# A change to a kernel

A Trainium2 kernel in Tile. Each change is traced through the code before it is run; then its result is given, and at the end why.

## The inputs

From the reference program:

~~~python
D_MODEL = 2048
BATCH = 1
SEQ = 256
DEPTH = 1
CTX_LEN = 256
GRID_W = 64
HEAD_DIM = D_MODEL // 16
N_HEADS_A = 8
N_KV_A = 2
GQA_GROUP = N_HEADS_A // N_KV_A
WINDOW = 128
BLOCK = 128
N_HEADS_B = 8
NB_ROWS = 8
NB_COLS = 16
D_FF = ((8 * D_MODEL // 3 + 255) // 256) * 256
CONV_W = 3
ROPE_BASE = 10000.0
EPS = 1e-6
NEG_INF = -1e30
W_QA = N_HEADS_A * HEAD_DIM
W_KA = N_KV_A * HEAD_DIM
W_B = N_HEADS_B * HEAD_DIM
SPLIT_WIDTHS = (W_QA, W_KA, W_KA, W_B, W_B, W_B, D_MODEL, D_MODEL)
SPLIT_POINTS = tuple(sum(SPLIT_WIDTHS[:i + 1]) for i in range(len(SPLIT_WIDTHS) - 1))
D_IN = sum(SPLIT_WIDTHS)
kernel_name = 'hybrid_dit_window_gqa_natten_convffn'
_drawn_inputs = setup_inputs
def setup_inputs(seed: int = 0) -> dict:
    key = jax.random.key(seed)
    ks = jax.random.split(key, 20)
    def nrm(k, shape, scale):
        return jax.random.normal(k, shape, jnp.float32) * scale
    def gain(k):
        return 1.0 + nrm(k, (DEPTH, D_MODEL), 0.05)
    return {
        'x': nrm(ks[0], (BATCH, SEQ, D_MODEL), 1.0),
        'c': nrm(ks[1], (BATCH, D_MODEL), 1.0),
        'ctx': nrm(ks[2], (BATCH, CTX_LEN, D_MODEL), 1.0),
        'c_ctx': nrm(ks[3], (D_MODEL,), 1.0),
        'w_mod': nrm(ks[4], (DEPTH, D_MODEL, 6 * D_MODEL), D_MODEL ** -0.5),
        'b_mod': nrm(ks[5], (DEPTH, 6 * D_MODEL), 0.01),
        'g_attn_pre': gain(ks[6]),
        'g_attn_post': gain(ks[7]),
        'g_ffn_pre': gain(ks[8]),
        'g_ffn_post': gain(ks[9]),
        'w_in': nrm(ks[10], (DEPTH, D_MODEL, D_IN), D_MODEL ** -0.5),
        'sink_a': nrm(ks[11], (DEPTH, N_HEADS_A), 1.0),
        'rpb_b': nrm(ks[12], (DEPTH, N_HEADS_B, 2 * NB_ROWS - 1, 2 * NB_COLS - 1), 0.5),
        'w_br_a': nrm(ks[13], (DEPTH, W_QA, D_MODEL), W_QA ** -0.5),
        'w_br_b': nrm(ks[14], (DEPTH, W_B, D_MODEL), W_B ** -0.5),
        'w_o': nrm(ks[15], (DEPTH, D_MODEL, D_MODEL), D_MODEL ** -0.5),
        'w_up': nrm(ks[16], (DEPTH, D_MODEL, 2 * D_FF), D_MODEL ** -0.5),
        'conv_w': nrm(ks[17], (DEPTH, CONV_W, 2 * D_FF), CONV_W ** -0.5),
        'conv_b': nrm(ks[18], (DEPTH, 2 * D_FF), 0.01),
        'w_down': nrm(ks[19], (DEPTH, D_FF, D_MODEL), D_FF ** -0.5),
    }
def setup_inputs(seed=0):
    import zlib
    import numpy as np
    out = dict(_drawn_inputs(seed))
    spreads = {}
    factors = {'b_mod': 2.933, 'sink_a': 8.0, 'conv_b': 8.0}
    for name, (base, spread) in spreads.items():
        noise = np.random.default_rng([zlib.crc32(name.encode()), seed]).standard_normal(out[name].shape)
        drawn = base * np.exp(spread * noise) if base else spread * noise
        out[name] = jnp.asarray(drawn.astype(out[name].dtype))
    for name, factor in factors.items():
        out[name] = (out[name] * factor).astype(out[name].dtype)
    return out
~~~

## The kernel

This version passes the check below. Parts that the changes do not touch are left out, as marked.

~~~python
from contextlib import ExitStack
import numpy as np
import concourse.bass as bass
import concourse.tile as tile
from concourse import mybir
from concourse._compat import with_exitstack
from concourse.masks import make_identity
F32 = mybir.dt.float32
F32R = mybir.dt.float32r
AF = mybir.ActivationFunctionType
ALU = mybir.AluOpType
P = 128
D = 2048
KT = D // P
S = 256
L = 256
T2 = S + L
HD = 128
NHA, NKVA, NHB = 8, 2, 8
GRP = NHA // NKVA
DFF = 5632
FT = DFF // P
NMOD = 96
EPS = 1e-6
NEG = -1e30
SCALE = HD ** -0.5
C_BMOD = 0
# ... lines 28 to 31 left out
C_CW = 160
C_CB = C_CW + 3 * 2 * FT
C_SINK = C_CB + 2 * FT
NCOL = C_SINK + NHA
B_V = 0
B_Q = 10
B_BR = B_Q + 16
B_WO = B_BR + 48
B_UP = B_WO + 16
B_DN = B_UP + 88
NBLK = B_DN + 44
NK1 = 6
NK2 = NKVA + NHB - NK1
ND = 4
SW = (KT - ND) * P // 4
KW = (NKVA + NHB) * P
@with_exitstack
def layer_kernel(ctx, tc, xc, xt, ccol, crow, wm_sc, wm_sd, wm_sh, wm_b, cols, wk, wkt, ws, rope, mask_a, bias_b, out):
    nc = tc.nc
    sync = nc.sync
    cp = ctx.enter_context(tc.tile_pool(name="cp", bufs=1))
    wp = ctx.enter_context(tc.tile_pool(name="wp", bufs=2))
    up = ctx.enter_context(tc.tile_pool(name="up", bufs=2))
    ps = ctx.enter_context(tc.tile_pool(name="ps", bufs=1, space=bass.MemoryType.PSUM))
    def acc(name):
        return ps.tile([P, 512], F32, tag="a", bufs=6, name=name)
    def bank(name):
        return ps.tile([P, 512], F32, tag="b", bufs=2, name=name)
    col = cp.tile([P, NCOL], F32, name="col")
    cc = cp.tile([P, KT, 32], F32, name="cc")
    ident = cp.tile([P, P], F32, name="ident")
    modx = cp.tile([P, 64], F32, name="modx")
    gcol = cp.tile([P, 2, KT], F32, name="gcol")
    bgc = cp.tile([P, KT], F32, name="bgc")
    eps = cp.tile([P, 1], F32, name="eps")
    nc.gpsimd.memset(cc, 0.0)
    nc.gpsimd.memset(eps, EPS)
    make_identity(nc, ident)
    sel = cp.tile([P, 2], F32, name="sel")
    nc.vector.tensor_reduce(
        out=sel[:], in_=ident[:].rearrange("p (j w) -> p w j", j=4)[:, 0:2, :], axis=mybir.AxisListType.X, op=ALU.add)
    c2 = col[:, C_CW : C_CW + 2 * KT].rearrange("p (k v) -> p k v", v=2)
    cp.tile([P, 80], F32, name="rim")
    nc.scalar.dma_start(out=c2, in_=ccol)
    nc.scalar.activation(cc[:, :, 0:2], c2, AF.Silu)
    x1d = tc.dram_tile([P, 2, D], F32, name="x1d")
    sild = tc.dram_tile([2 * KT, P], F32, name="sild")
    ggd = tc.dram_tile([2, KT, P], F32, name="ggd")
# ... lines 80 to 82 left out
    def raw_block(src, shape=(P, 2048), parts=1):
        nraw[0] += 1
        r = wp.tile([P, 2048], F32, tag="raw", bufs=4, name=f"raw{nraw[0]}")
        n = int(np.prod(shape[1:]))
        v = r[:, :n]
        for q in range(0, n, n // parts):
            w = slice(q, q + n // parts) if parts > 1 else slice(None)
            sync.dma_start(out=v[:, w] if len(shape) == 2 else v.rearrange("p (a b) -> p a b", a=shape[1]), in_=src[:, w] if parts > 1 else src)
        return v
    def split(hi, lo, src, after=None):
        with ExitStack() as es:
            if after:
                es.enter_context(tc.issue_after(after[0]))
            a_ = nc.scalar.activation(hi, src, AF.Copy)
        with ExitStack() as es:
            if after:
                es.enter_context(tc.issue_after(after[1]))
            v_ = nc.vector.tensor_tensor(out=lo, in0=src, in1=hi, op=ALU.subtract)
        return a_.ins, v_.ins
    def halves(r, off, pool=None, after=None):
        n = r.shape[-1]
        b = 1 if pool else 2
        h, lo = (
            (pool or wp).tile([P, 2048 + 128], F32R, tag=f"w{q}", bufs=b, name=f"w{q}{nraw[0]}")[:, off : off + 2048]
            for q in "hl")
        for q in (slice(0, n // 2), slice(n // 2, n)):
            last[:] = split(h[:, q], lo[:, q], r[:, q], after)
        return h, lo
    srcs = [(wk[k, :, : NK1 * P], (P, NK1 * P)) for k in range(2)]
    srcs += [(wk[2 * g : 2 * g + 2, :, : NK1 * P].rearrange("k p n -> p k n"), (P, 2, NK1 * P)) for g in range(1, 8)]
    b0 = len(srcs)
    srcs += [(ws[i], (P, 2048)) for i in range(NBLK)]
    raws, parts, nblk, place, queue, last = {}, {q: None for q in range(b0)}, [b0], {}, {}, []
    def load_to(i):
        for q in range(min(i, len(srcs) - 1) + 1):
            if q not in raws:
                raws[q] = raw_block(*srcs[q])
    def split_to(i):
        load_to(i)
        for q in range(min(i, len(srcs) - 1) + 1):
            if q not in parts:
                parts[q] = halves(raws[q], 8 if q - b0 < B_Q else 0, place.get(q), queue.get(q))
    def block(ahead=2, split=True):
        i = nblk[0]
        nblk[0] += 1
        split_to(i + 1 if split else i)
        load_to(i + ahead)
        return parts[i]
    def mm2(pt, wh, wl, act, k0, n, kk0, first, last, step=P, off=0):
        for i in range(n):
            a = act[:, kk0 + i]
            w = slice((k0 + i) * step + off, (k0 + i) * step + off + P)
            nc.tensor.matmul(pt[:, :], wh[:, w], a, start=first and i == 0, stop=False, skip_group_check=True)
            nc.tensor.matmul(pt[:, :S], wl[:, w], a[:, 0], start=False, stop=last and i == n - 1, skip_group_check=True)
    def add_halves(out_, pt, nm):
        t = up.tile([P, S], F32, tag="half", bufs=2, name=f"half_{nm}")
        a_ = nc.scalar.activation(t[:], pt[:, S:], AF.Copy)
        v_ = nc.vector.tensor_tensor(out=out_, in0=pt[:, :S], in1=t[:], op=ALU.add)
        return a_.ins, v_.ins
    def rstd_of(pt, dst):
        nc.scalar.activation(dst, pt, AF.Sqrt, scale=1.0 / D, bias=eps[:, 0:1])
        nc.vector.reciprocal(dst, dst)
    held, mod_end = [], [48]
    def load_mod():
        if nmod[0] + len(held) < mod_end[0]:
            held.append(raw_block(wm_b[nmod[0] + len(held)]))
    def mods(n, row, ahead=1):
        for _ in range(min(n, mod_end[0] - nmod[0])):
            if not held:
                load_mod()
            r = held.pop(0)
            j = nmod[0]
            nmod[0] += 1
            if ahead:
                load_mod()
            nc.vector.scalar_tensor_tensor(
                out=r, in0=r, scalar=1.0, in1=row, op0=ALU.mult, op1=ALU.mult, accum_out=modx[:, j : j + 1])
    def silu_row(pool, tag="crb", bufs=1, v=0, like=F32):
        r = pool.tile([P, D + (0 if like == F32 else 128)], like, tag=tag, bufs=bufs, name=f"crb{v}_{nmod[0]}")
        r = r if like == F32 else r[:, :D].bitcast(F32)
        sync.dma_start(out=r, in_=sild[v * KT : v * KT + KT].rearrange("a b -> (a b)").partition_broadcast(P))
        return r
    def warm_sqrt(src, nm):
        t = up.tile([P, 1], F32, tag="warm", bufs=1, name=f"warm_{nm}")
        nc.scalar.activation(t[:], src, AF.Sqrt)
    def gain_cols(i, j0, g0, pool):
        g = pool.tile([P, 120], F32, tag="gr", bufs=1, name=f"gr{i}")[:, :KT]
        nc.vector.tensor_tensor(
            out=g, in0=modx[:, j0 : j0 + KT], in1=col[:, C_BMOD + 32 + j0 : C_BMOD + 32 + j0 + KT], op=ALU.add)
        nc.vector.tensor_tensor(out=g, in0=g, in1=col[:, g0 : g0 + KT], op=ALU.mult)
        return g
    def gain_dram(i, g):
        pt = bank(f"ptg{i}")
        nc.tensor.transpose(pt[:KT, :P], g, ident[:])
        e = up.tile([P, P], F32, tag="half", bufs=2, name=f"ge{i}")
        nc.scalar.activation(e[:KT, :], pt[:KT, :P], AF.Copy)
        sync.dma_start(out=ggd[i], in_=e[:KT, :])
    def gain_row(i, dst):
        sync.dma_start(out=dst, in_=ggd[i].rearrange("a b -> (a b)").partition_broadcast(P))
    def keep_busy(n, nm):
        pt = bank(f"busy_{nm}")
        for _ in range(n):
            nc.tensor.matmul(pt[:, :P], ident[:], ident[:], start=True, stop=True)
    zs = ExitStack()
    with ExitStack() as mx:
        hp = mx.enter_context(tc.tile_pool(name="hp", bufs=1))
        hx = hp.tile([P, KT, 2, S], F32R, name="hx")
        with ExitStack() as at:
            ap = at.enter_context(tc.tile_pool(name="ap", bufs=1, side="right"))
            kT = ap.tile([P, NKVA + NHB, T2], F32, name="kT")
            ones = kT[:, 0, :P]
            nc.gpsimd.memset(ones, 1.0)
            def rope_of(t, which, nm):
                tr = up.tile([P, S], F32, tag="half", bufs=2, name=f"tr_{nm}")
                for a, b in ((0, 64), (64, 0)):
                    nc.scalar.activation(tr[a : a + 64, :], t[b : b + 64, :], AF.Copy)
                nc.vector.tensor_tensor(out=t, in0=t, in1=rp[:, 2 * which], op=ALU.mult)
                nc.vector.tensor_tensor(out=tr[:], in0=tr[:], in1=rp[:, 2 * which + 1], op=ALU.mult)
                nc.vector.tensor_tensor(out=t, in0=t, in1=tr[:], op=ALU.add)
            kv = at.enter_context(ExitStack())
            hcp = kv.enter_context(tc.tile_pool(name="hcp", bufs=1))
            hc = hcp.tile([P, KT, 2, L], F32R, name="hc")
            shc = hcp.tile([P, 2, KT], F32, name="shc")
            hh = (hx, hc)
            st = kv.enter_context(ExitStack())
            sp = st.enter_context(tc.tile_pool(name="sp", bufs=1, side="right"))
            xn = sp.tile([P, KT, T2], F32, name="xn")
            ssq = sp.tile([P, T2], F32, tag="ssq", bufs=1, name="ssq")
            Gc = sp.tile([P, KT, 2], F32, name="Gc")
            sh0 = sp.tile([P, ND, 2], F32, name="sh0")
            rsc = {}
            def load_sc(k):
                if k < KT:
                    rsc[k] = raw_block(wm_sc[k], parts=1 if k else 2)
            def load_xn(k, n=2):
                if k < KT:
                    sync.dma_start(out=xn[:, k : k + n], in_=xc[:, k : k + n])
            load_sc(0)
            load_to(0)
            load_xn(0, 1)
            sync.dma_start(out=col[:, :C_CW], in_=cols[:, :C_CW])
            load_sc(1)
            load_xn(1, 1)
            load_to(1)
            nc.vector.scalar_tensor_tensor(
                out=bgc[:], in0=col[:, C_BMOD + KT : C_BMOD + 2 * KT], scalar=1.0,
                in1=col[:, C_GPRE1 : C_GPRE1 + KT], op0=ALU.add, op1=ALU.mult)
            def narrow(k, n):
                pm = bank(f"pm{k}")
                for t in range(n):
                    for q in range(KT):
                        j = q % 4
                        nc.tensor.matmul(
                            pm[32 * j : 32 * j + 32, t * P : t * P + P], cc[:, q, :], rsc[k + t][:, q * P : q * P + P],
                            start=q < 4, stop=q >= KT - 4, skip_group_check=True)
                return pm
            def evacuated(k, n, pm):
                ev = up.tile([P, 2 * P], F32, tag="half", bufs=2, name=f"ev{k}")
                e_ = nc.scalar.activation(ev[:, : n * P], pm[:, : n * P], AF.Copy)
                if k == 0:
                    queue[0] = (e_.ins, e_.ins)
                return ev
            def scale_of(k, n, ev):
                pt = bank(f"ptm{k}")
                for t in range(n):
                    nc.tensor.matmul(pt[:, 2 * t : 2 * t + 2], ev[:, t * P : t * P + P], sel[:], start=True, stop=True)
                for t in range(n):
                    nc.vector.tensor_scalar(
                        out=Gc[:, k + t, :], in0=pt[:, 2 * t : 2 * t + 2], scalar1=col[:, C_GPRE1 + k + t : C_GPRE1 + k + t + 1],
                        scalar2=bgc[:, k + t : k + t + 1], op0=ALU.mult, op1=ALU.add)
                for t in range(k, k + n):
                    for v in range(2):
                        h_, x_, g_ = hh[v][:, t], xn[:, t, v * S : v * S + S], Gc[:, t, v : v + 1]
                        a_ = nc.scalar.activation(h_[:, 0], x_, AF.Copy, scale=g_)
                        v_ = nc.vector.scalar_tensor_tensor(
                            out=h_[:, 1], in0=x_, scalar=g_, in1=h_[:, 0], op0=ALU.mult, op1=ALU.subtract)
                return a_.ins, v_.ins
            def squares(k, after):
                sq = sp.tile([P, 2, T2], F32, tag="sq", bufs=2, name=f"sq{k}")
                with tc.issue_after(after):
                    nc.scalar.activation(sq[:], xn[:, k : k + 2], AF.Square)
                if k:
                    nc.vector.tensor_tensor(out=sq[:, 0], in0=sq[:, 0], in1=sq[:, 1], op=ALU.add)
                    nc.vector.tensor_tensor(out=ssq[:], in0=ssq[:], in1=sq[:, 0], op=ALU.add)
                else:
                    nc.vector.tensor_tensor(out=ssq[:], in0=sq[:, 0], in1=sq[:, 1], op=ALU.add)
            ru = {}
            def load_unit(u):
                if u < KT + KT // 2:
                    ru[u] = sp.tile([P, 2, T2], F32, tag="sq", bufs=2, name=f"ru{u}").rearrange("p a b -> p (a b)")
                    k = 2 * (u - KT)
                    sync.dma_start(
                        out=ru[u].rearrange("p (a b) -> p a b", a=2),
                        in_=wk[k : k + 2, :, NK1 * P :].rearrange("k p n -> p k n"))
            def unit(u):
                if u < KT:
                    n, raw = NK1 * P, raws[u if u < 2 else 1 + u // 2]
                    o = u % 2 * n if u > 1 else 0
                else:
                    n, raw, o = 2 * NK2 * P, ru.pop(u), 0
                h = wp.tile([P, 2048 + 128], F32R, tag="wh", bufs=2, name=f"ku{u}")
                step = 2 * P if u == 0 else n
                for q in range(0, n, step):
                    split(h[:, q : q + step], h[:, n + q : n + q + step], raw[:, o + q : o + q + step], queue.get(u))
                return h[:, :n], h[:, n : 2 * n]
            shrow, rsd, ndot = [], {}, [0]
            junk = kT[:, NK1:].rearrange("p a b -> p (a b)")
            def load_sd(t):
                if t < ND:
                    rsd[t] = sp.tile([P, D], F32, tag="sd", bufs=1, name=f"sd{t}")
                    sync.dma_start(out=rsd[t], in_=wm_sd[t])
            def dot(after=None):
                t, v = divmod(ndot[0], 2)
                ndot[0] += 1
                with ExitStack() as es:
                    if after:
                        es.enter_context(tc.issue_after(after))
                    nc.vector.scalar_tensor_tensor(
                        out=rsd[t][:] if v else junk, in0=rsd[t][:], scalar=1.0, in1=shrow[v], op0=ALU.mult, op1=ALU.mult,
                        accum_out=sh0[:, t, v : v + 1])
                if v:
                    nc.vector.tensor_scalar(
                        out=shc[:, :, t], in0=sh0[:, t], scalar1=col[:, C_BMOD + t : C_BMOD + t + 1], scalar2=None, op0=ALU.add)
                    load_sd(t + 1)
            def keys(pk, wh, wl, o, k):
                w = slice(o, o + P)
                for a, wt in ((0, wh), (1, wh), (0, wl)):
                    for v in range(2):
                        nc.tensor.matmul(
                            pk[:, v * S : v * S + S], wt[:, w], hh[v][:, k, a],
                            start=k == 0 and a == 0 and wt is wh and v == 0, stop=k == KT - 1 and wt is wl,
                            skip_group_check=True)
            order = st.enter_context(ExitStack())
# ... lines 316 to 323 left out
            for k in range(KT):
# ... lines 325 to 334 left out
                if k == 2:
                    cr = sp.tile([P, D], F32, tag="sd", bufs=1, name="cr")[: 2 * KT, :P]
# ... lines 337 to 351 left out
                for i in range(NK1):
# ... lines 353 to 368 left out
                    if k == KT - 2 and i == 3:
                        pss = bank("pss")
                        nc.tensor.matmul(pss[:], ones, ssq[:], start=True, stop=True)
                        rs = sp.tile([P, T2], F32, tag="ssq", bufs=1, name="rs")
# ... lines 373 to 375 left out
            def whole(k):
                for v in range(2):
                    h_, x_, s_ = hh[v][:, k], xn[:, k, v * S : v * S + S], shc[:, v, k : k + 1]
                    nc.scalar.activation(h_[:, 0], x_, AF.Identity, bias=s_)
                    nc.vector.scalar_tensor_tensor(
                        out=h_[:, 1], in0=x_, scalar=s_, in1=h_[:, 0], op0=ALU.add, op1=ALU.subtract)
# ... lines 382 to 384 left out
            for k in range(KT):
# ... lines 386 to 411 left out
                for i in range(k % 4 == 1, NK2):
                    keys(pk[i], *units[KT + k // 2], (k % 2) * NK2 * P + i * P, k)
                    if k == KT - 2 and i < 2:
# ... lines 415 to 417 left out
                        ev = up.tile([P, 2 * P], F32, tag="half", bufs=2, name=f"evsh{i}")
# ... lines 419 to 429 left out
                    if k == KT - 1 and i == 2:
                        pt = bank("ptsd")
                        nc.tensor.transpose(pt[: 2 * KT, :P], shc[:].rearrange("p a b -> p (a b)"), ident[:])
                        ev = up.tile([P, 2 * P], F32, tag="half", bufs=2, name="evsd")
# ... lines 434 to 442 left out
            vp = at.enter_context(tc.tile_pool(name="vp", bufs=1, side="right"))
            vv = vp.tile([P, 4, 1280], F32, name="vv")
            cbp = kv.enter_context(tc.tile_pool(name="cbp", bufs=1))
            rp = vp.tile([P, 4, S], F32, name="rp")
            sync.dma_start(out=rp, in_=rope)
            shr = []
            for v in range(2):
                shr.append(cbp.tile([P, D], F32, tag="row", bufs=2, name=f"shr{v}"))
                sync.dma_start(out=shr[v], in_=shd[v].partition_broadcast(P))
            junk = cbp.tile([P, D], F32, name="junk")
            kb = cbp.tile([P, NKVA + NHB, 2], F32, name="kb")
# ... lines 454 to 456 left out
            def key_bias(i):
                for v in range(2):
                    o_ = slice(v * S, v * S + S)
                    nc.scalar.activation(kT[:, i, o_], kT[:, i, o_], AF.Identity, bias=kb[:, i, v : v + 1])
# ... lines 461 to 499 left out
            bzp = at.enter_context(tc.tile_pool(name="bzp", bufs=1, side="right"))
            bz = bzp.tile([P, 7, S], F32, name="bz")
            sync.dma_start(out=bz[:, 0:2], in_=mask_a)
            nc.gpsimd.memset(bz[:, 6], 0.0)
            gq = mx.enter_context(tc.tile_pool(name="gq", bufs=2))
            sgs, gpool = {}, [gq]
            op = mx.enter_context(tc.tile_pool(name="op", bufs=1))
            ob = op.tile([P, 2 * NHA, S], F32, name="ob")
            at2 = at.enter_context(tc.tile_pool(name="at2", bufs=2, side="right"))
            def gate_done(j, i):
                def f(pg):
                    g = gpool[j > 1].tile([P, S], F32, tag=f"g{i}", bufs=3 if j > 1 else 2, name=f"g{j}_{i}")
                    add_halves(g[:], pg, f"g{j}_{i}")
                    sgs[j, i] = g
                return f
            qs, ra = {}, {}
            def q_split(hd, t):
                qs[hd] = at2.tile([P, 2, S], F32R, tag="q", bufs=3, name=f"q{hd}")
                split(qs[hd][:, 0], qs[hd][:, 1], t)
            def q_rope(hd):
                if hd < NHA:
                    t = ra.pop(hd)
                    rope_of(t[:], 0, f"q{hd}")
                    q_split(hd, t[:])
            def q_done(hd):
                def f(pq):
                    qt_ = at2.tile([P, S], F32, tag="rq", bufs=1, name=f"rq{hd}")
                    if hd < NHA:
                        ra[hd] = qt_
                        add_halves(qt_[:], pq, f"q{hd}")
                    else:
                        t = up.tile([P, S], F32, tag="half", name=f"qb{hd}")
                        nc.scalar.activation(t[:], pq[:, S:], AF.Copy, scale=SCALE)
                        nc.vector.scalar_tensor_tensor(
                            out=qt_[:], in0=pq[:, :S], scalar=SCALE, in1=t[:], op0=ALU.mult, op1=ALU.add)
                        q_split(hd, qt_[:])
# ... lines 536 to 538 left out
            def fill(half):
                if half == 0:
                    n = len(todo)
                    if not n:
                        return
                    cur[:] = [block(2), acc(f"pq{n}"), todo.pop(0)]
                if cur:
                    (wh, wl), pq, done = cur
                    mm2(pq, wh, wl, hx, 8 * half, 8, 8 * half, half == 0, half == 1)
                    if half == 1:
                        done(pq)
                        cur.clear()
            pTs, sms, ks, vs = {}, {}, {}, {}
            def keys_of(hd):
                i = NHB + hd // GRP if hd < NHA else hd - NHA
                if i not in ks:
                    ks[i] = [at2.tile([P, T2], F32R, tag=f"k{q}", bufs=1, name=f"k{q}_{i}") for q in range(2)]
                    split(ks[i][0][:], ks[i][1][:], kT[:, i])
                return ks[i]
            def vals_of(hd):
                i = hd // GRP if hd < NHA else 2 + hd - NHA
                if i not in vs:
                    vs[i] = [at2.tile([P, 4, P], F32R, tag=f"v{q}", bufs=1, name=f"v{q}_{i}") for q in range(2)]
                    split(vs[i][0][:], vs[i][1][:], vv[:, :, i * P : i * P + P])
                return vs[i]
            def scores(hd):
# ... lines 565 to 569 left out
                st_ = at2.tile([P, 2, 4], F32, tag="st", bufs=3, name=f"st{hd}")
                for qt in range(2):
# ... lines 572 to 575 left out
                    sm = sms[hd, qt] = at2.tile([P, T2], F32, tag="sm", bufs=4, name=f"sm{hd}_{qt}")
# ... lines 577 to 586 left out
                    nc.vector.reciprocal(z, z)
                    nc.vector.tensor_scalar(out=sm[:], in0=sm[:], scalar1=z, scalar2=None, op0=ALU.mult)
            def transposes(hd):
                pT = pTs[hd] = at2.tile([P, 4, 2, S], F32R, tag="pT", bufs=1, name=f"pT{hd}")
                for qt in range(2):
                    pt = bank(f"pt{hd}_{qt}")
                    for b in range(4):
                        nc.tensor.transpose(pt[:, b * P : b * P + P], sms[hd, qt][:, b * P : b * P + P], ident[:])
                    cs = slice(qt * P, qt * P + P)
                    split(pT[:, :, 0, cs], pT[:, :, 1, cs], pt[:].rearrange("p (b q) -> p b q", b=4))
            def values(hd):
                vh, vl = vals_of(hd)
                po = acc(f"po{hd}")
                for b in range(4):
                    for q, (v_, a) in enumerate(((vh, 0), (vh, 1), (vl, 0))):
                        nc.tensor.matmul(
                            po[:, :S], v_[:, b], pTs[hd][:, b, a], start=b == 0 and q == 0, stop=b == 3 and q == 2)
                nc.scalar.activation(ob[:, hd], po[:, :S], AF.Copy)
            NH = NHA + NHB
            fill(0)
# ... lines 607 to 628 left out
        zp = zs.enter_context(tc.tile_pool(name="zp", bufs=1, side="right"))
        zz = zp.tile([P, KT, 2, S], F32R, name="zz")
        br = zs.enter_context(ExitStack())
        gp = br.enter_context(tc.tile_pool(name="gp", bufs=2, side="right"))
        gpool.append(gp)
        crb = silu_row(gp)
        oab = gp.tile([P, 2 * NHA, 2, S], F32R, bufs=1, name="oab")
        def gate(j, i):
            wh, wl = block()
            pg = acc(f"pg{j}_{i}")
            mm2(pg, wh, wl, hx, 0, KT, 0, True, True)
            mods(1 if (j, i) not in ((1, 1), (2, 0)) else 0, crb[:])
            gate_done(j, i)(pg)
            nc.scalar.activation(sgs[j, i][:], sgs[j, i][:], AF.Sigmoid)
        for j in range(KT):
# ... lines 644 to 661 left out
            for i in range(2):
                pb = acc(f"pb{j}_{i}")
                mm2(pb, wh, wl, oab, i * 8, 8, i * 8, True, True)
                t = gp.tile([P, S], F32, tag="bt", name=f"bt{j}_{i}")
                add_halves(t[:], pb, f"b{j}_{i}")
                nc.vector.tensor_tensor(out=sg[i][:], in0=sg[i][:], in1=t[:], op=ALU.mult)
            nc.vector.tensor_tensor(out=sg[0][:], in0=sg[0][:], in1=sg[1][:], op=ALU.add)
            split(zz[:, j, 0], zz[:, j, 1], sg[0][:])
        br.close()
    def norm_gain(act, nk, yg, grow, ss, nm, lead, done, extra=None):
        for c in range(4):
            py = [acc(f"py_{nm}{c}_{t}") for t in range(2)]
            cs = slice(c * 512, c * 512 + 512)
            def part(wts, g, t):
                wh, wl = wts
                for kk in range(4):
                    k = 4 * g + kk
                    w = slice(kk * 512, kk * 512 + 512)
                    for q, (a, wt) in enumerate(((0, wh), (1, wh), (0, wl))):
                        nc.tensor.matmul(
                            py[t][:], act[:, k, a, t * P : t * P + P], wt[:, w],
                            start=k == 0 and q == 0, stop=k == nk - 1 and q == 2)
            def close(t, after=None):
                with ExitStack() as es:
                    if after:
                        es.enter_context(tc.issue_after(after))
                    nc.scalar.activation(yg[:, t, cs], py[t][:], AF.Square, accum_out=ss[:, t, c : c + 1])
                nc.vector.tensor_tensor(out=yg[:, t, cs], in0=py[t][:], in1=grow[:, cs], op=ALU.mult)
            n = nk // 4
            for g in range(n if c < 3 else n - lead):
                wts = block(3)
                for t in range(2):
                    part(wts, g, t)
                if extra:
                    extra(c, g)
            if c < 3:
                for t in range(2):
                    close(t)
                if c == 1:
                    warm_sqrt(ss[:, 0, 0:1], nm)
            else:
                wts, after = [], None
                for g in range(n - lead, n):
                    wts.append(block(3))
                    part(wts[-1], g, 0)
                for t in range(2):
                    if t:
                        for i, g in enumerate(range(n - lead, n)):
                            part(wts[i], g, 1)
                    close(t, after)
                    after = done(t)
    def rstd_tok(ss, r):
        nc.vector.tensor_reduce(out=r, in_=ss[:, :3], axis=mybir.AxisListType.X, op=ALU.add)
        nc.vector.tensor_scalar(out=r, in0=r, scalar1=1.0 / D, scalar2=EPS, op0=ALU.mult, op1=ALU.add)
        nc.scalar.activation(r, ss[:, 3:4], AF.Sqrt, scale=1.0 / D, bias=r)
        nc.vector.reciprocal(r, r)
    hs = ctx.enter_context(ExitStack())
    h2p = hs.enter_context(tc.tile_pool(name="h2p", bufs=1))
    h2 = h2p.tile([P, KT, 2, S], F32R, name="h2")
    with ExitStack() as ys:
        yp = ys.enter_context(tc.tile_pool(name="yp", bufs=1))
        x1 = yp.tile([P, 2, D], F32, name="x1")
        def beside(c, g):
            if g == 2 and c in (1, 2):
                sync.dma_start(out=x1[:, c - 1], in_=xt[:, c - 1])
            if c < 3 and g:
                mods(1, crb[:], (c, g) != (2, 3))
            if (c, g) == (2, 3):
                nc.vector.tensor_tensor(
                    out=modx[:, 16:48], in0=modx[:, 16:48], in1=col[:, C_BMOD + 48 : C_BMOD + 80], op=ALU.add)
                nc.vector.scalar_tensor_tensor(
                    out=gcol[:, 1, :], in0=modx[:, 32:48], scalar=1.0, in1=col[:, C_GPRE2 : C_GPRE2 + KT],
                    op0=ALU.add, op1=ALU.mult)
        yg = yp.tile([P, 2, D], F32, name="yg")
        grow = yp.tile([P, D], F32, name="grow")
        ss = yp.tile([P, 2, 2, 4], F32, name="ss")
        r = yp.tile([P, 2, 52], F32, name="r")
        crb = silu_row(yp)
        gain_row(0, grow)
        place[b0 + B_UP - 1] = yp
        def residual(t):
            rstd_tok(ss[:, 0, t], r[:, 0, t : t + 1])
            for c in range(4):
                cs = slice(c * 512, c * 512 + 512)
                v_ = nc.vector.scalar_tensor_tensor(
                    out=x1[:, t, cs], in0=yg[:, t, cs], scalar=r[:, 0, t : t + 1], in1=x1[:, t, cs],
                    op0=ALU.mult, op1=ALU.add)
                a_ = nc.scalar.activation(yg[:, t, cs], x1[:, t, cs], AF.Square, accum_out=ss[:, 1, t, c : c + 1])
            if t == 0:
                rstd_tok(ss[:, 1, t], r[:, 1, t : t + 1])
                return a_.ins
            else:
                v_ = v_.ins
                for c in range(3):
                    with tc.issue_after(v_):
                        v_ = scaled(0, c)
                with tc.issue_after(v_):
                    rstd_tok(ss[:, 1, t], r[:, 1, t : t + 1])
                scaled(1, 0)
                a_ = scaled(1, 1)
                scaled(1, 2)
                with tc.issue_after(a_):
                    a_ = scaled(0, 3)
                with tc.issue_after(a_):
                    scaled(1, 3)
                for q in range(2):
                    sync.dma_start(out=x1d[:, q], in_=x1[:, q])
        def scaled(t, c):
            cs = slice(c * 512, c * 512 + 512)
            if c == 3 or (t, c) == (1, 1):
                return nc.scalar.activation(yg[:, t, cs], x1[:, t, cs], AF.Copy, scale=r[:, 1, t : t + 1]).ins
            return nc.vector.tensor_scalar(
                out=yg[:, t, cs], in0=x1[:, t, cs], scalar1=r[:, 1, t : t + 1], scalar2=None, op0=ALU.mult).ins
        norm_gain(zz, KT, yg, grow, ss[:, 0], "o", 2, residual, beside)
        zs.close()
        pu = [acc(f"pu0_{i}") for i in range(4)]
        keep_busy(26, "2")
        def turned(pt, j, o):
            for t in range(2):
                nc.tensor.transpose(pt[:, o + t * P : o + t * P + P], yg[:, t, j * P : j * P + P], ident[:])
        pt0 = acc("ptx0b")
        for b in range(8):
            pt = (acc if b % 2 else bank)(f"ptx{b}")
            for f in range(2):
                turned(pt, 2 * b + f, f * S)
                if b == f == 0:
                    turned(pt0, 0, 0)
            for f in range(2):
                j = 2 * b + f
                g_, s_ = gcol[:, 1, j : j + 1], modx[:, 16 + j : 17 + j]
                px = pt[:, f * S : f * S + S]
                t_ = up.tile([P, S], F32, tag="half", bufs=2, name=f"h2t{j}")
                if j % 2:
                    nc.scalar.activation(t_[:], px, AF.Identity, scale=g_, bias=s_)
                else:
                    nc.vector.tensor_scalar(out=t_[:], in0=px if j else pt0[:, :S], scalar1=g_, scalar2=s_, op0=ALU.mult, op1=ALU.add)
                a_ = nc.scalar.activation(h2[:, j, 0], px, AF.Identity, scale=g_, bias=s_)
                v_ = nc.vector.tensor_tensor(out=h2[:, j, 1], in0=t_[:], in1=h2[:, j, 0], op=ALU.subtract)
                if j == 3:
                    queue[b0 + B_UP + 1] = (a_.ins, v_.ins)
    fp = ctx.enter_context(tc.tile_pool(name="fp", bufs=1, side="right"))
    cv = hs.enter_context(tc.tile_pool(name="cv", bufs=2))
    crb = silu_row(cv)
    mod_end[0] = 64
    ff = fp.tile([P, FT, 2, S], F32R, name="ff")
    def evac(pu, f):
        u = cv.tile([P, S], F32, tag="u", name=f"u{f}")
        return u, add_halves(u[:], pu, f"u{f}")
    def conv(u, f, i):
        a = cv.tile([P, S], F32, tag=f"a{i}", name=f"a{f}")
        cw = [col[:, C_CW + 3 * f + q : C_CW + 3 * f + q + 1] for q in range(3)]
        nc.scalar.activation(a[:], u[:], AF.Identity, scale=cw[1], bias=col[:, C_CB + f : C_CB + f + 1])
        nc.vector.scalar_tensor_tensor(
            out=a[:, 1:], in0=u[:, : S - 1], scalar=cw[0], in1=a[:, 1:], op0=ALU.mult, op1=ALU.add)
        nc.vector.scalar_tensor_tensor(
            out=a[:, : S - 1], in0=u[:, 1:], scalar=cw[2], in1=a[:, : S - 1], op0=ALU.mult, op1=ALU.add)
        return a
    def gate(j, a, g):
        nc.scalar.activation(g[:], g[:], AF.Silu)
        nc.vector.tensor_tensor(out=a[:], in0=a[:], in1=g[:], op=ALU.mult)
        split(ff[:, j, 0], ff[:, j, 1], a[:])
    for g in range(4):
        wh, wl = block(3)
        for kk in range(4):
            k = 4 * g + kk
            for i in range(4):
                mm2(pu[i], wh, wl, h2, kk, 1, k, k == 0, k == KT - 1, step=512, off=i * P)
    def early(j):
        gate(j, *(conv(evac(pu[2 * j + i], j + i * FT)[0], j + i * FT, i) for i in range(2)))
    late, p, aa = [lambda: early(0), lambda: late.append(lambda: early(1))], None, {}
    for j in range(2, FT + 1):
        for i in range(2):
            now, late = late, []
            if p is not None:
                j_, i_ = (j, 0) if i else (j - 1, 1)
                f = j_ + i_ * FT
                u, queue[nblk[0] + 1] = evac(p, f)
                def rest(u=u, f=f, j=j_, i=i_):
                    aa[j, i] = conv(u, f, i)
                    if i:
                        late.append(lambda: gate(j, aa.pop((j, 0)), aa.pop((j, 1))))
                now.append(rest)
            if j < FT:
                wh, wl = block(3)
            with tc.issue_after(last[0]), tc.issue_after(last[1]):
                for fn in now:
                    fn()
                mods(i if j % 2 == 0 and j > 3 else 0, crb[:])
                if (j, i) == (40, 0):
                    gr = gain_cols(1, 48, C_GPOST2, cv)
            if j == 43 and i == 0:
                gain_dram(1, gr)
            if j < FT:
                p = acc(f"pu{j}_{i}")
                mm2(p, wh, wl, h2, 0, KT, 0, True, True)
            else:
                p = None
    hs.close()
    yp = ctx.enter_context(tc.tile_pool(name="yp2", bufs=1))
    x1 = yp.tile([P, 2, D], F32, name="x1b")
    sync.dma_start(out=x1, in_=x1d)
    yg = yp.tile([P, 2, D], F32, name="yg2")
    grow = yp.tile([P, D], F32, name="grow2")
    ss = yp.tile([P, 2, 4], F32, name="ss_2")
    r = yp.tile([P, 2], F32, name="r_2")
    gain_row(1, grow)
    def finish(t):
        rstd_tok(ss[:, t], r[:, t : t + 1])
        for c in range(4):
            cs = slice(c * 512, c * 512 + 512)
            nc.vector.scalar_tensor_tensor(
                out=x1[:, t, cs], in0=yg[:, t, cs], scalar=r[:, t : t + 1], in1=x1[:, t, cs],
                op0=ALU.mult, op1=ALU.add)
            (sync if c % 2 else nc.scalar).dma_start(out=out[:, t, cs], in_=x1[:, t, cs])
    norm_gain(ff, FT, yg, grow, ss, "d", 2, finish)
def _constants():
    half = HD // 2
# ... lines 879 to 882 left out
    for a, pos in ((0, t // 64), (half, t % 64)):
        ang = inv[:, None] * pos.astype(np.float32)[None, :]
        for b, sgn in ((0, -1.0), (n, 1.0)):
            cos[a + b : a + b + n] = np.cos(ang)
# ... lines 887 to 889 left out
    rope = np.ascontiguousarray(np.stack([cos * sc, sin * sc, cos, sin], axis=1)[perm]).astype(np.float32)
    q, k = np.arange(S)[:, None], np.arange(S)[None, :]
    m = np.where(np.abs(k - q) <= 128, 0.0, NEG).astype(np.float32)
    mask = np.ascontiguousarray(m.reshape(2, P, S).transpose(1, 0, 2))
# ... lines 894 to 897 left out
    ok = (kc >= st) & (kc < st + 16)
    return rope, perm, mask, dr, dc, ok
_INS = ["xc", "xt", "ccol", "crow", "wm_sc", "wm_sd", "wm_sh", "wm_b", "cols", "wk", "wkt", "ws", "rope", "mask_a", "bias_b"]
def _layout(x, c, ctx, c_ctx, w_mod, b_mod, g_attn_pre, g_attn_post, g_ffn_pre, g_ffn_post,
# ... lines 902 to 905 left out
    def feat(a):
        return a.T.reshape(KT, P, -1).transpose(1, 0, 2)
    def cols_of(v):
        return v.reshape(-1, P).T
    def units(w):
        k, n = w.shape
        return w.reshape(k // P, P, n // P, P).transpose(2, 1, 0, 3)
    o = {}
    xf, cf = feat(x), feat(ctx)
# ... lines 915 to 923 left out
    o["cols"] = np.concatenate(
        [cols_of(f(b_mod)[0]), cols_of(f(g_attn_pre)[0]), cols_of(f(g_attn_post)[0]), cols_of(f(g_ffn_pre)[0]),
         cols_of(f(g_ffn_post)[0]), cw, cols_of(f(conv_b)[0]), np.broadcast_to(f(sink_a)[0][None, :], (P, NHA))],
        axis=1)
    ws = np.empty((NBLK, P, 2048), w_in.dtype)
# ... lines 929 to 933 left out
    def slabs(w, n):
        k = 2048 // n
        return w.reshape(-1, k, P, w.shape[1] // n, n).transpose(3, 0, 2, 1, 4).reshape(-1, P, 2048)
# ... lines 937 to 960 left out
    bias = np.where(ok[None], f(rpb_b)[0][:, dr, dc], np.float32(NEG)).astype(np.float32)
    o["bias_b"] = bias.reshape(NHB, 2, P, S).transpose(0, 2, 1, 3)
    return {k: np.ascontiguousarray(o[k]) for k in _INS}
def kernel(**inputs):
# ... lines 965 to 971 left out
    for name in _INS:
        a = laid[name]
        arrays[f"in_{name}_dram"] = a
        args.append(nc.dram_tensor(f"in_{name}_dram", a.shape, _mybir.dt.from_np(a.dtype), kind="ExternalInput").ap())
    args.append(nc.dram_tensor("out_0_dram", (P, 2, D), _mybir.dt.from_np(np.dtype("float32")), kind="ExternalOutput").ap())
# ... lines 977 to 982 left out
~~~

## The check

Each version is built for the chip and then run in the instruction-level simulator with its race detector on. The run must end, and the outputs must be finite and agree with the reference within bounds. A version can fail by a data race, a semaphore race, a deadlock, NaN or inf, wrong values, a read of memory that it has not written, or a refusal by the build. The simulator fills memory that was never written with NaN and refuses most reads of bytes that still belong to an earlier tile. Tile gives a tile its slot at its first write; tiles of one tag take their slots in the order in which the code first writes them, while other ready work may be reordered; a deadlock over slots is found when the kernel is built.

## Change 1, to the kernel above

~~~diff
--- before.py
+++ after.py
@@ -182,7 +182,8 @@
     def keep_busy(n, nm):
         pt = bank(f"busy_{nm}")
         for _ in range(n):
-            nc.tensor.matmul(pt[:, :P], ident[:], ident[:], start=True, stop=True)
+            p_ = nc.tensor.matmul(pt[:, :P], ident[:], ident[:], start=True, stop=True)
+        return p_.ins
     zs = ExitStack()
     with ExitStack() as mx:
         hp = mx.enter_context(tc.tile_pool(name="hp", bufs=1))
@@ -713,8 +714,9 @@
     def rstd_tok(ss, r):
         nc.vector.tensor_reduce(out=r, in_=ss[:, :3], axis=mybir.AxisListType.X, op=ALU.add)
         nc.vector.tensor_scalar(out=r, in0=r, scalar1=1.0 / D, scalar2=EPS, op0=ALU.mult, op1=ALU.add)
-        nc.scalar.activation(r, ss[:, 3:4], AF.Sqrt, scale=1.0 / D, bias=r)
+        a_ = nc.scalar.activation(r, ss[:, 3:4], AF.Sqrt, scale=1.0 / D, bias=r)
         nc.vector.reciprocal(r, r)
+        return a_.ins
     hs = ctx.enter_context(ExitStack())
     h2p = hs.enter_context(tc.tile_pool(name="h2p", bufs=1))
     h2 = h2p.tile([P, KT, 2, S], F32R, name="h2")
@@ -739,64 +741,88 @@
         crb = silu_row(yp)
         gain_row(0, grow)
         place[b0 + B_UP - 1] = yp
+        dg = {}
         def residual(t):
             rstd_tok(ss[:, 0, t], r[:, 0, t : t + 1])
-            for c in range(4):
+            if t:
+                diagonal(0, t)
+                cs = slice(3 * 512, 4 * 512)
+                px = acc("px")
+                with tc.issue_after(keep_busy(8, "2")):
+                    nc.tensor.matmul(px[:], dg[0, t][:], yg[:, t, cs], start=True, stop=False)
+                p_ = nc.tensor.matmul(px[:], ident[:], x1[:, t, cs], start=False, stop=True)
+                dg["px"] = p_.ins
+            for c in range(3 if t else 4):
                 cs = slice(c * 512, c * 512 + 512)
                 v_ = nc.vector.scalar_tensor_tensor(
                     out=x1[:, t, cs], in0=yg[:, t, cs], scalar=r[:, 0, t : t + 1], in1=x1[:, t, cs],
                     op0=ALU.mult, op1=ALU.add)
-                a_ = nc.scalar.activation(yg[:, t, cs], x1[:, t, cs], AF.Square, accum_out=ss[:, 1, t, c : c + 1])
+                n = 3 if t and c == 1 else c
+                if t and c == 1:
+                    with tc.issue_after(a_.ins):
+                        a_ = nc.scalar.activation(yg[:, t, 3 * 512 :], px[:], AF.Square, accum_out=ss[:, 1, t, 1:2])
+                if t and c == 2:
+                    with tc.issue_after(v_.ins):
+                        v_ = nc.vector.scalar_tensor_tensor(
+                            out=yg[:, t, cs], in0=x1[:, t, cs], scalar=1.0, in1=x1[:, t, cs], op0=ALU.mult, op1=ALU.mult,
+                            accum_out=ss[:, 1, t, n : n + 1])
+                else:
+                    with tc.issue_after(a_.ins if t and c else v_.ins):
+                        a_ = nc.scalar.activation(yg[:, t, cs], x1[:, t, cs], AF.Square, accum_out=ss[:, 1, t, n : n + 1])
+            cs = slice(3 * 512, 4 * 512)
             if t == 0:
                 rstd_tok(ss[:, 1, t], r[:, 1, t : t + 1])
+                diagonal(1, t)
                 return a_.ins
+            with tc.issue_after(v_.ins):
+                e_ = rstd_tok(ss[:, 1, t], r[:, 1, t : t + 1])
+                diagonal(1, t)
+            with tc.issue_after(e_):
+                nc.scalar.activation(x1[:, t, cs], px[:], AF.Copy)
+            for q in range(2):
+                sync.dma_start(out=x1d[:, q], in_=x1[:, q])
+        def diagonal(n, t):
+            dg[n, t] = yp.tile([P, P], F32, name=f"dg{n}_{t}")
+            if n:
+                nc.vector.tensor_scalar(out=dg[n, t][:], in0=ident[:], scalar1=r[:, n, t : t + 1], scalar2=None, op0=ALU.mult)
             else:
-                v_ = v_.ins
-                for c in range(3):
-                    with tc.issue_after(v_):
-                        v_ = scaled(0, c)
-                with tc.issue_after(v_):
-                    rstd_tok(ss[:, 1, t], r[:, 1, t : t + 1])
-                scaled(1, 0)
-                a_ = scaled(1, 1)
-                scaled(1, 2)
-                with tc.issue_after(a_):
-                    a_ = scaled(0, 3)
-                with tc.issue_after(a_):
-                    scaled(1, 3)
-                for q in range(2):
-                    sync.dma_start(out=x1d[:, q], in_=x1[:, q])
-        def scaled(t, c):
-            cs = slice(c * 512, c * 512 + 512)
-            if c == 3 or (t, c) == (1, 1):
-                return nc.scalar.activation(yg[:, t, cs], x1[:, t, cs], AF.Copy, scale=r[:, 1, t : t + 1]).ins
-            return nc.vector.tensor_scalar(
-                out=yg[:, t, cs], in0=x1[:, t, cs], scalar1=r[:, 1, t : t + 1], scalar2=None, op0=ALU.mult).ins
+                nc.scalar.activation(dg[n, t][:], ident[:], AF.Copy, scale=r[:, n, t : t + 1])
         norm_gain(zz, KT, yg, grow, ss[:, 0], "o", 2, residual, beside)
         zs.close()
         pu = [acc(f"pu0_{i}") for i in range(4)]
-        keep_busy(26, "2")
-        def turned(pt, j, o):
-            for t in range(2):
-                nc.tensor.transpose(pt[:, o + t * P : o + t * P + P], yg[:, t, j * P : j * P + P], ident[:])
+        def turned(pt, j, o, t):
+            return nc.tensor.matmul(
+                pt[:, o + t * P : o + t * P + P], x1[:, t, j * P : j * P + P], dg[1, t][:], start=True, stop=True).ins
+        ptx = [bank(f"ptx{b}") for b in range(2)]
         pt0 = acc("ptx0b")
+        with tc.issue_after(dg["px"]):
+            p_ = turned(pt0, 0, 0, 0)
+        for j in range(4):
+            with tc.issue_after(p_):
+                p_ = turned(ptx[j // 2], j, j % 2 * S, 0)
+        with tc.issue_after(p_):
+            p_ = keep_busy(8, "3")
         for b in range(8):
-            pt = (acc if b % 2 else bank)(f"ptx{b}")
+            pt = ptx[b] if b < 2 else (acc if b % 4 > 1 else bank)(f"ptx{b}")
             for f in range(2):
-                turned(pt, 2 * b + f, f * S)
-                if b == f == 0:
-                    turned(pt0, 0, 0)
+                for t in range(b < 2, 2):
+                    with tc.issue_after(p_):
+                        turned(pt, 2 * b + f, f * S, t)
+                        if b == f == 0:
+                            turned(pt0, 0, 0, 1)
             for f in range(2):
                 j = 2 * b + f
                 g_, s_ = gcol[:, 1, j : j + 1], modx[:, 16 + j : 17 + j]
                 px = pt[:, f * S : f * S + S]
                 t_ = up.tile([P, S], F32, tag="half", bufs=2, name=f"h2t{j}")
-                if j % 2:
-                    nc.scalar.activation(t_[:], px, AF.Identity, scale=g_, bias=s_)
-                else:
-                    nc.vector.tensor_scalar(out=t_[:], in0=px if j else pt0[:, :S], scalar1=g_, scalar2=s_, op0=ALU.mult, op1=ALU.add)
-                a_ = nc.scalar.activation(h2[:, j, 0], px, AF.Identity, scale=g_, bias=s_)
-                v_ = nc.vector.tensor_tensor(out=h2[:, j, 1], in0=t_[:], in1=h2[:, j, 0], op=ALU.subtract)
+                for q in (slice(0, P), slice(P, S)) if j == 0 else (slice(0, S),):
+                    if j % 2:
+                        nc.scalar.activation(t_[:, q], px[:, q], AF.Identity, scale=g_, bias=s_)
+                    else:
+                        nc.vector.tensor_scalar(
+                            out=t_[:, q], in0=(px if j else pt0)[:, q], scalar1=g_, scalar2=s_, op0=ALU.mult, op1=ALU.add)
+                    a_ = nc.scalar.activation(h2[:, j, 0, q], px[:, q], AF.Identity, scale=g_, bias=s_)
+                    v_ = nc.vector.tensor_tensor(out=h2[:, j, 1, q], in0=t_[:, q], in1=h2[:, j, 0, q], op=ALU.subtract)
                 if j == 3:
                     queue[b0 + B_UP + 1] = (a_.ins, v_.ins)
     fp = ctx.enter_context(tc.tile_pool(name="fp", bufs=1, side="right"))
~~~

### Trace

1. Hunks in order.
   - `keep_busy` keeps its last matmul and returns `p_.ins`. It still draws its tile from `bank(...)`, tag "b".
   - `rstd_tok` returns the Sqrt instruction.
   - `residual` gains `dg`, `diagonal`, a PSUM tile `px` (tag "a"), a `keep_busy(8, "2")` inside token tile 1, two matmuls into `px`, a reordered use of `ss[:, 1, t, n]`, and a late copy of `px` into `x1`.
   - `scaled` goes.
   - `turned` becomes a matmul of `x1` against `dg[1, t]`.
   - `ptx[0]` and `ptx[1]` are drawn with `bank`. `keep_busy(8, "3")` sits between the t=0 and t=1 halves. Tag choice for b≥2 becomes `b % 4 > 1`.
   - The `j == 0` evacuation is split by token half.

2. `px` arithmetic. `dg[0, 1]` is `ident * r[:, 0, 1]`, so `lhsT.T @ rhs` gives row-scaled `yg`. The second matmul adds `ident.T @ x1` with `start=False`. That equals the `x1` update that the loop `range(3 if t else 4)` now skips for c=3. Both operands are F32 in SBUF, the output is 512 fp32 columns, one bank, and nothing else sits in that bank between them. The Trainium skill states that a first matmul clears the bits and later ones accumulate, which is what these flags ask for.

3. Is every column of `ss[:, 1, 1]` written before `rstd_tok`? At t=1:
   - c=0 writes column 0.
   - c=1 writes column 1 from `px`, then column 3 from x1 chunk 1 (`n = 3`).
   - c=2 writes column 2 on the vector engine.

   All four columns are there. At t=0, n=c covers 0 to 3. The name `a_` is first used at c=1, after c=0 bound it; for t=0 the expression `a_.ins if t and c else v_.ins` never touches it. That question closes.

4. Does overwriting `yg[:, 1, 1536:]` with squares hurt the `px` matmul? The matmul read of that slice precedes the activation, and the activation also reads `px`, so the read-after-write on `px` orders them. The final `activation(x1[:, t, cs], px[:], AF.Copy)` overwrites a slice that the identity matmul read before producing `px`; the same dependency covers it. The `x1d` stores come after it in the code and read what it wrote.

5. SBUF growth: three tiles of 512 bytes in `yp`, 1536 bytes. Live bytes per partition in this phase from printed lines:
   - `cp` 2080+2048+512+256+128+64+32+32+320 = 5472.
   - `wp` 4·8192 + 4·8704 = 67584.
   - `up` 2048+32 = 2080.
   - `h2` 32768 and `zz` 32768.
   - `yp` 16384+16384+8192+64+416+8192+2·8704 = 67040.

   The sum is 207712, and 209248 with the growth. The Trainium skill gives about 208 KiB usable, 212992 bytes, so it fits as far as the printed tiles show.

6. Tag "a", six slots. First writes in code order are `py_o3_0`, `py_o3_1`, `px`, `pt0`, `ptx2`, `ptx3`, `ptx6`, `ptx7`, then `pu0_0` to `pu0_3`. The `pu` tiles are named earlier but take slots only at their first matmul, after the b loop. `px` ends at its copy to `x1`, which waits only for `e_`. At most a few are live together, so this tag supplies slots.

7. Tag "b", two slots: `ps.tile([P, 512], F32, tag="b", bufs=2, name=name)`. First writes in code order:
   - `busy_2`, 8 matmuls, no reader.
   - `ptx0`, written by `turned(ptx[j // 2], j, j % 2 * S, 0)` at j=0 and j=1.
   - `ptx1`, at j=2 and j=3.
   - `busy_3`, from `p_ = keep_busy(8, "3")`.
   - `ptx4`, `ptx5`.

   `busy_2` ends with its own matmuls, so `ptx0` and `ptx1` obtain the two slots. What is left for `busy_3`?

8. `busy_3` needs `ptx0` or `ptx1` released. A tile is released after all its accessors. For `ptx0` these include `turned(pt, 2 * b + f, f * S, t)` at b=0, t=1 (`range(True, 2)` runs t=1 only) and the evacuations of j=0 and j=1. For `ptx1` they are the same at b=1, for j=2 and j=3.

9. Could those t=1 matmuls run before `busy_3`? They are traced inside `with tc.issue_after(p_)`, where `p_` was rebound to the last matmul of `busy_3`, on the same engine. Each therefore has an edge to `busy_3`'s last matmul. In turn `busy_3` sits inside `with tc.issue_after(p_)` of the j=3 t=0 matmul, so it cannot take its slot ahead of `ptx0` or `ptx1`; first-write order within the tag says the same.

10. The cycle is thus: `busy_3`'s first matmul waits for a slot of tag "b"; the slot waits for the t=1 matmuls and their readers; the t=1 matmuls wait for `busy_3`'s last matmul. Could a third bank be found? Six "a" banks plus two "b" banks are all eight of PSUM, and tags do not lend slots. The old code called `keep_busy(26, "2")` before any `ptx` tile was written, so its tile was finished by then.

11. Remaining places. The `turned` product `x1.T @ diag(r)` gives the transposed, scaled block, with `dg[1, 0]` and `dg[1, 1]` written by the vector engine after the reciprocals. For j=0 the halves of `pt0` and `ptx0` are both written by t=0 and t=1 calls. `issue_after` with an instruction of another engine adds no edge for the activation following `v_.ins`, so no further cycle arises there. Later `ptx4` and `ptx5` would wait only for earlier evacuations.

12. Weighing: the numerics, columns and space hold on the printed lines. The slot cycle of tag "b" is present on every schedule and lies entirely in printed code. The forecast is a deadlock over slots, expected to be reported when the kernel is built.

Verdict before the run: it deadlocks (chance of passing: 3 in 100).

### Result

The version deadlocked.

~~~text
DeadlockException: Deadlock detected!
Tile busy_3_7643 (needed by I-7644, InstMatmult from kernel.py::185) is waiting for a slot of tag 'b' of pool 'ps' (bufs=2); all of that tag's slots are held by ptx0_7635, ptx1_7636.
Tile raw195_7850 (needed by I-7851, InstDMACopy from kernel.py::90) is waiting for a slot of tag 'raw' of pool 'wp' (bufs=4); all of that tag's slots are held by raw191_7516, raw192_7536, raw193_7770, raw194_7810.
If the tiles on a line above must be live at the same time, raise bufs= for their tag or give some of them another tag.
  line 1003, in kernel: with _tile.TileContext(nc) as tc:
~~~

## Trying a fix

Step 10 found it: `busy_3_7643`, needed by I-7644, waits for tag 'b' while `ptx0_7635` and `ptx1_7636` hold both slots. The raw195 line likely follows, through `queue[b0 + B_UP + 1]`. `busy_3` needs a bank outside that pair; tag "a" has one.

~~~diff
--- before.py
+++ after.py
@@ -180,6 +180,6 @@
     def gain_row(i, dst):
         sync.dma_start(out=dst, in_=ggd[i].rearrange("a b -> (a b)").partition_broadcast(P))
-    def keep_busy(n, nm):
-        pt = bank(f"busy_{nm}")
+    def keep_busy(n, nm, of=bank):
+        pt = of(f"busy_{nm}")
         for _ in range(n):
             p_ = nc.tensor.matmul(pt[:, :P], ident[:], ident[:], start=True, stop=True)
@@ -802,5 +802,5 @@
                 p_ = turned(ptx[j // 2], j, j % 2 * S, 0)
         with tc.issue_after(p_):
-            p_ = keep_busy(8, "3")
+            p_ = keep_busy(8, "3", acc)
         for b in range(8):
             pt = ptx[b] if b < 2 else (acc if b % 4 > 1 else bank)(f"ptx{b}")
~~~

`busy_3` now takes a tag "a" slot after `px` and `pt0`; the `py_o2` tiles are finished by then, and `ptx2` and `ptx3` come later, so six slots suffice. Then the t=1 products run, `ptx0` and `ptx1` are evacuated and the raw blocks flow. Still open is a fault that the deadlock hid: values of the new products. These looked sound, so passing is likely. Chance of passing: 86 in 100.

The patched version passed the check.

The pass bears out the forecast: with `busy_3` drawn by `acc`, the cycle is gone and the values agree, though the patched version was not run on a chip. The patch cures the fault and keeps all of the change, its `issue_after` edges included; the price is one more user of the six tag "a" slots. `busy_2` stays on tag "b", whose slots it leaves in time.

## Why change 1 failed

A tile's slot is given back after all its accessors, so a cycle closes when every slot of a tag is held and each holder has an access that waits for a newcomer of that tag. Before the change `keep_busy(26, "2")` stood ahead of the first `ptx` write, so its tile waited for no slot that a `ptx` tile held.

On a chip. The build stops while the instructions are being ordered, so no program exists and nothing reaches a chip.

The trace in hindsight. The forecast was right, and by the reported cause. Steps 7 to 10 decided it. The space sums of step 5 recount to 207712 and 209248.

Step 6 is loose at "which waits only for `e_`": the copy also depends on the matmuls into `px`, as step 4 had noted, but `e_` already comes after a read of `px`, so this adds no wait. Step 11 is false at "`ptx4` and `ptx5` would wait only for earlier evacuations": their `turned` calls also stand under `with tc.issue_after(p_)`, behind the last `busy_3` matmul. Neither touches the verdict. The pass of the patched version settles the doubts over columns and sums in the shared code, in the simulator's terms.

To carry over. When a change places a new user of a shared tag between the first and the last accesses of other tiles of that tag, count the slots held there, and check whether order or data edges make the last accesses of every holder wait for the newcomer.
